# A change to a kernel

A Trainium2 kernel in raw Bass. Each change is traced through the code before it is run; then its result is given, and at the end why.

## The inputs

From the reference program:

~~~python
D_MODEL = 1024
BATCH = 1
SEQ = 256
DEPTH = 1
D_MIX = D_MODEL
D_LRU = D_MIX // 2
N_LRU_BLOCKS = 8
LRU_BLOCK = D_LRU // N_LRU_BLOCKS
CONV_WIDTH = 4
RG_C = 8.0
N_HEADS = 8
HEAD_DIM = (D_MIX - D_LRU) // N_HEADS
D_ATTN = N_HEADS * HEAD_DIM
ROT_DIM = HEAD_DIM // 4
ROPE_THETA = 500000.0
MOBA_BLOCK = 256
MOBA_TOPK = 3
Q_CHUNK = 8
MEM_LEN = 256
N_XHEADS = 4
XHEAD_DIM = D_MODEL // N_XHEADS
N_GROUPS = 4
EXPERTS_PER_GROUP = 8
N_EXPERTS = N_GROUPS * EXPERTS_PER_GROUP
EXPERT_TOPK = 2
D_FF_EXPERT = D_MODEL // 2
MOE_ROWS = 128
D_IN = 2 * D_LRU + 3 * D_ATTN
EPS = 1e-6
kernel_name = 'hymba_rglru_moba_hmoe_block'
~~~

The reference program's inputs, by name, type and shape:

~~~text
x: float32 [1, 256, 1024]
mem: float32 [1, 256, 1024]
norm_mix: float32 [1, 1024]
w_in: float32 [1, 1024, 2560]
conv_w: float32 [1, 4, 512]
conv_b: float32 [1, 512]
w_rg: float32 [1, 8, 64, 64]
b_rg: float32 [1, 512]
w_ig: float32 [1, 8, 64, 64]
b_ig: float32 [1, 512]
lru_lambda: float32 [1, 512]
norm_lru_out: float32 [1, 512]
norm_attn_out: float32 [1, 512]
w_out: float32 [1, 1024, 1024]
norm_cross: float32 [1, 1024]
norm_mem: float32 [1, 1024]
w_xq: float32 [1, 1024, 1024]
w_xkv: float32 [1, 1024, 2048]
w_xo: float32 [1, 1024, 1024]
norm_ffn: float32 [1, 1024]
w_router_group: float32 [1, 1024, 4]
b_router_group: float32 [1, 4]
w_router_expert: float32 [1, 1024, 32]
b_router_expert: float32 [1, 32]
w_gate_up: float32 [1, 32, 1024, 1024]
w_down: float32 [1, 32, 512, 1024]
norm_final: float32 [1024]
~~~

## The kernel

This version passes the check below. Parts that the changes do not touch are left out, as marked.

~~~python
from contextlib import ExitStack
import concourse.bass as bass
import numpy as np
from concourse import mybir
F32 = mybir.dt.float32
F32R = mybir.dt.float32r
I32 = mybir.dt.int32
ALU = mybir.AluOpType
ACT = mybir.ActivationFunctionType
AX = mybir.AxisListType
P = 128
D = 1024
S = 256
NH = S // P
KC = D // P
DL = 512
CT = DL // P
# ... lines 18 to 23 left out
GROUPS = 4
EXPERTS = 32
# ... lines 26 to 29 left out
UNITS = 12
SLOTS = 32
BATCH = P // SLOTS
BATCHES = EXPERTS // BATCH
# ... lines 34 to 36 left out
EXPERT_UNITS = [(11, 7, 8), (10, 6, 9), (1, 2, 0), (3, 4, 5)]
# ... lines 38 to 56 left out
N_ROUTES = GROUPS + EXPERTS
CONSTS = {}
for _name, _cols in (("ident", P), ("before", P), ("causal", S), ("ones", P), ("iota", EXPERTS),
# ... lines 60 to 62 left out
def constants():
    t = np.zeros((P, N_CONSTS), np.float32)
# ... lines 65 to 67 left out
    i = np.arange(P)
    put("ident", np.eye(P))
    put("before", i[:, None] < i[None, :])
    put("causal", np.where(np.arange(S)[None, :] - P <= i[:, None], 0.0, -BIG))
    put("ones", 1.0)
    put("iota", np.arange(EXPERTS)[None, :])
    rot = 2 * HALF_ROT
    inv_freq = np.float32(500000.0) ** (-np.arange(0, rot, 2, dtype=np.float32) / np.float32(rot))
    angle = np.arange(S, dtype=np.float32)[:, None] * inv_freq[None, :].astype(np.float32)
    for name, f in (("cos", np.cos), ("sin", np.sin)):
        put(name, f(angle).astype(np.float32).reshape(NH, P, HALF_ROT).transpose(1, 0, 2).reshape(P, -1))
    put("power", -0.5)
    return t
def lay_out_params(inputs):
    return np.concatenate([np.asarray(inputs[name]).reshape(n, P) for name, (_, n) in PARAMS.items()]).T
def lay_out_dense(inputs):
    def columns(name, a):
        return np.asarray(inputs[name])[0].reshape(KC, P, -1).transpose(1, 0, 2)[:, :, a:a + 512]
# ... lines 86 to 88 left out
    t = np.zeros((HALVES, P, HALF), np.float32)
    for m in range(HALVES):
# ... lines 91 to 93 left out
            block = columns("w_out", 512 * part)[:, row:row + CT, :]
        elif name in BY_COLUMNS:
            block = columns(*source[name])[:, :, 256 * part:256 * part + 256]
        else:
            block = columns(*source[name])[:, CT * part:CT * part + CT, :]
        t[m] = block.reshape(P, HALF)
# ... lines 100 to 106 stand in the diff
    router = np.concatenate([np.asarray(inputs["w_router_group"])[0], np.asarray(inputs["w_router_expert"])[0]], axis=1)
    bias = np.concatenate([np.asarray(inputs["b_router_group"]), np.asarray(inputs["b_router_expert"])], axis=1)
    blocks = np.zeros((P, 2, CT, P), np.float32)
    for n, name in enumerate(("w_rg", "w_ig")):
        w = np.asarray(inputs[name])[0]
        for b in range(w.shape[0]):
            r = HD * (b % 2)
            blocks[r:r + HD, n, b // 2, r:r + HD] = w[b]
    return np.concatenate([router.reshape(KC, P, N_ROUTES).transpose(1, 0, 2).reshape(P, -1),
                           np.broadcast_to(bias, (P, N_ROUTES)), blocks.reshape(P, -1)], axis=1)
# ... lines 117 to 136 left out
JOBS += [("Tf0", 1), ("Tf1", 1), ("route0", 1), ("route1", 1), ("Tf2", 1), ("Tf3", 1), ("rank", 1), ("over", 1)]
BANKS = 8
OVER = 384
ACC_BANKS = (0, 1, 2, 3)
LATE = {"xo0": 6, "xo1": 7, "xo2": 4, "xo3": 5, "Tf0": 6, "Tf1": 7, "Tf2": 4, "Tf3": 5,
        "route0": 6, "route1": 7, "rank": 5, "over": 6}
BANK_OF, FILLS, FREED_BEFORE, FREED_AFTER = {}, {}, {}, {}
_fills, _reads = [0] * BANKS, [0] * BANKS
for _n, (_name, _parts) in enumerate(JOBS):
# ... lines 146 to 151 left out
def block_kernel(nc, x, mem, dense, w_gate_up, w_down, norm_final, early, late, out):
    with ExitStack() as ctx:
        def sb(name, shape, dt=F32):
            return ctx.enter_context(nc.sbuf_tensor(name, shape, dt))[:]
        def sem(name):
            return ctx.enter_context(nc.semaphore(name))
        with (nc.sbuf_tensor("landing", [P, 2 * UNIT], F32) as landing,
              nc.sbuf_tensor("split_w", [P, 3 * UNIT], F32R) as split_w,
              nc.sbuf_tensor("split_act", [P, 2 * UNIT], F32R) as split_act,
              nc.sbuf_tensor("work", [P, 4 * UNIT], F32) as work):
# ... lines 162 to 168 stand in the diff
        small = sb("small", [P, 9 * P])
        take, gtake = (small[:, a:a + NH * P].rearrange("p (h e s) -> p h e s", h=NH, e=BATCH) for a in (0, 2 * P))
        ntake = sb("ntake", [P, NH, P])
        give = small[:, 4 * P:6 * P]
        th, hid, hidT = (small[:, a:a + P] for a in (6 * P, 7 * P, 8 * P))
        rankm_more = sb("rankm", [P, NH, EXPERTS + BATCH])
        rankm = rankm_more[:, :, 0:EXPERTS]
        gates = sb("gates", [P, NH, EXPERTS])
        stat = sb("stat", [P, 64])
        soft = sb("soft", [P, 64])
        lru = sb("lru", [P, 32])
        flag = sb("flag", [P, 1], I32)
        psum = ctx.enter_context(nc.psum_tensor("psum", [P, BANKS, 512], F32))[:]
        def unit(u):
            return ring[:, u * UNIT:(u + 1) * UNIT]
# ... lines 184 to 193 left out
        def bank(b):
            return psum[:, b, :]
        def pb(job):
            return bank(BANK_OF[job])
# ... lines 198 to 207 left out
        sqT = tiles(scratch(7, 1024, 2048), KC)
# ... lines 209 to 253 left out
        loaded = [[sem(f"loaded{u}_{side}") for side in range(2)] for u in range(UNITS)]
# ... lines 255 to 284 left out
        gu_used = sem("gu_used")
        gu_tanh, gu_half, hid_ready = sem("gu_tanh"), sem("gu_half"), sem("hid_ready")
        hid_turned, hidT_ready = sem("hid_turned"), sem("hidT_ready")
        y_done, y_act, y_dve = sem("y_done"), sem("y_act"), sem("y_dve")
        scattered = sem("scattered")
        ov_normed, ov_turned, ov_xT = sem("ov_normed"), sem("ov_turned"), sem("ov_xT")
        ov_loaded, ov_gu, ov_tanh, ov_half, ov_hid = (
# ... lines 292 to 304 stand in the diff
        ov_g = spare(10, 1024, 1)
        ov_gates = spare(10, 1088, NH * EXPERTS).rearrange("p (h e) -> p h e", h=NH)
        SS, MS, RS = 0, 16, 32
        SUB, FINAL = 8, 12
# ... lines 309 to 315 stand in the diff
            eng.wait_ge(freed[BANK_OF[job]], FREED_AFTER[job])
        def await_first_read(eng, job):
            eng.wait_ge(freed[BANK_OF[job]], FREED_BEFORE[job] + 1)
        def await_split(eng, m):
            by_pool = sum(n in POOL_LO for n in range(m + 1))
# ... lines 321 to 323 left out
        def await_half_used(eng, m):
            if LAST_JOB[m]:
                await_fill(eng, LAST_JOB[m])
# ... lines 327 to 330 left out
        def _(sp):
            def load_expert(e, j, part, sides=range(2)):
                u = EXPERT_UNITS[j][part]
                src = w_gate_up[e, part] if part < 2 else w_down[e]
                for side in sides:
                    sp.dma_start(unit(u)[:, HALF * side:HALF * side + HALF], src[side]).then_inc(loaded[u][side], 16)
            def load_half(m):
                if m >= RAW:
                    await_split(sp, m - RAW)
                sp.dma_start(raw(m, chunks_of(m)), half_source(m)).then_inc(raw_loaded[m % RAW], 16)
            for h in range(NH):
                sp.dma_start(res[:, h], x_in[:, h]).then_inc(x_loaded[h], 16)
            sp.dma_start(ctab, early).then_inc(early_loaded, 16)
            load_half(0)
            load_half(1)
            sp.dma_start(memraw, mem_in).then_inc(mem_loaded, 16)
            load_half(2)
            sp.dma_start(bd.rearrange("p c n -> p (c n)"), late[:, (KC + 1) * N_ROUTES:]).then_inc(bd_loaded, 16)
            load_half(3)
            sp.dma_start(latetab, late[:, 0:(KC + 1) * N_ROUTES]).then_inc(router_loaded, 16)
            sp.wait_ge(w_lo_first, 1)
            for m in range(4, HALVES):
                if m == UNIT_11_AT:
                    load_expert(0, 0, 0)
                if m == MIXER_DONE_AT:
                    await_fill(sp, "out7")
                    load_expert(0, 0, 1)
                    load_expert(0, 0, 2)
                load_half(m)
            await_split(sp, HALVES - 4)
            load_expert(2, 2, 0, (0,))
            await_fill(sp, "xs3")
            load_expert(1, 1, 0, (1,))
            for c in range(4):
                await_fill(sp, f"Txp{c}")
            load_expert(1, 1, 2, (1,))
            await_fill(sp, "xv3")
            load_expert(1, 1, 1)
            await_split(sp, HALVES - 3)
            load_expert(2, 2, 0, (1,))
            await_fill(sp, "xpv3")
            load_expert(1, 1, 0, (0,))
            load_expert(1, 1, 2, (0,))
            for side in range(2):
                await_split(sp, HALVES - 2 + side)
                load_expert(2, 2, 2, (side,))
            await_half_used(sp, HALVES - 3)
            load_expert(2, 2, 1)
            await_half_used(sp, HALVES - 2)
            load_expert(3, 3, 0)
# ... lines 381 to 400 stand in the diff
                        for side in range(2):
# ... lines 402 to 412 stand in the diff
        @block.tensor
        def _(pe):
            mm, tr = nc.tensor.matmul, nc.tensor.transpose
            def begin(job):
                if FREED_BEFORE[job]:
                    pe.wait_ge(freed[BANK_OF[job]], FREED_BEFORE[job])
                return pb(job)
# ... lines 420 to 429 left out
            def channels(m, job, src, turned=None):
                await_split(pe, m)
                w = slot(m, KC)
                b = begin(job)
                for c in range(2):
                    for k in range(KC):
                        if turned and c == 0 and k % 2 == 0:
                            await_read(pe, f"{turned}{k // 2}")
                        if m == 0 and c == 0 and k == CT:
                            pe.wait_ge(w_lo_first, 1)
                        for n, (a, t) in enumerate(((1, 0), (0, 1), (0, 0))):
                            i = mm(b[:, 256 * c:256 * c + 256], w[a][:, k, P * c:P * c + P], src[t][:, k, :],
                                   start=k == 0 and n == 0, stop=k == KC - 1 and n == 2)
                end(i, job)
            def tokens(m, jobs, src, k0, first=True, last=True, turned=None, halves=range(NH)):
                await_split(pe, m)
                w = slot(m, CT)
                for h in halves:
                    b = begin(jobs[h]) if first else pb(jobs[h])
                    for k in range(CT):
                        if turned and h == 0 and k % 2 == 0:
                            await_read(pe, f"{turned}{(k0 + k) // 2}")
                        for n, (t, a) in enumerate(((1, 0), (0, 1), (0, 0))):
                            i = mm(b, src[t][:, k0 + k, P * h:P * h + P], w[a][:, k, :],
# ... lines 454 to 486 left out
            for c in range(4):
                await_read(pe, f"Tqk{c}")
# ... lines 489 to 505 left out
            for c in range(4):
                await_read(pe, f"Tm{c}")
# ... lines 508 to 524 left out
            for c in range(6):
                await_read(pe, f"Tp{c}")
            for h in range(NH):
                await_read(pe, f"v{h}")
# ... lines 529 to 546 left out
            for c in range(2):
                await_read(pe, f"pv{c}")
            tokens(16, ["out2", "out3"], ys_, CT)
            tokens(17, ["out6", "out7"], ys_, CT)
            for c in range(4):
                await_read(pe, f"out{c}")
            turn("Th", res, (0, 1))
            tokens(18, ["xv0", "xv1"], ms_, 0, last=False)
            for c in range(4, 8):
                await_read(pe, f"out{c}")
# ... lines 557 to 561 left out
            for c in range(4):
                await_read(pe, f"xk{c}")
                await_read(pe, f"xq{c}")
# ... lines 565 to 585 left out
            for c in range(4):
                await_read(pe, f"Txp{c}")
            for n in range(XH):
                for h in range(NH):
                    await_read(pe, f"xv{2 * (n // 2) + h}")
# ... lines 591 to 596 left out
            def open_sum(cb):
                for h in range(NH):
                    b = ACC_BANKS[2 * h + cb]
                    pe.wait_ge(freed[b], READS_IN_A[b])
                    mm(bank(b), ident, res[:, h, 512 * cb:512 * cb + 512], start=True, stop=True,
                           skip_group_check=True)
            tokens_whole(26, ["xo0", "xo1"], ys_, "xpv")
            tokens(28, ["xo2", "xo3"], ys_, 0, last=False)
            for c in (0, 1):
                await_read(pe, f"xo{c}")
            turn("Tf", res, (0, 1))
            tokens(29, ["xo2", "xo3"], ys_, CT, first=False)
            def route(part):
                for h in range(NH):
                    if part == 0:
                        begin(f"route{h}")
                    for c in (2 * part, 2 * part + 1):
                        await_read(pe, f"Tf{c}")
# ... lines 615 to 621 left out
            for c in (2, 3):
                await_read(pe, f"xo{c}")
            turn("Tf", res, (2, 3))
            route(1)
# ... lines 626 to 629 left out
            mm(b[:, 0:EXPERTS], const("before"), picked[:, 0], start=True, stop=True)
            mm(b[:, EXPERTS:2 * EXPERTS], const("before"), picked[:, 1], start=True, stop=False)
            end(mm(b[:, EXPERTS:2 * EXPERTS], ones, picked[:, 0], start=False, stop=True), "rank")
            open_sum(1)
            GATHER, HY, GU = 4, 6, 7
            for h in range(NH):
                await_read(pe, f"route{h}")
            await_read(pe, "rank")
            pe.wait_ge(over_ready, 1)
            begin("over")
            end(mm(pb("over")[:, OVER:OVER + NH * EXPERTS], ones, rt(12).rearrange("p h e -> p (h e)"), start=True,
                   stop=True), "over")
            with pe.Fori(0, BATCHES) as g:
                pe.wait_ge(taken, g + 1)
                for part in range(2):
                    for k in range(CT):
                        for h in range(NH):
                            c = CT * part + k
                            i = mm(bank(GATHER + part)[:, P * k:P * k + P], res[:, h, P * c:P * c + P],
                                   ntake[:, h], start=h == 0, stop=h == NH - 1)
                    i.then_inc(gathered, 1)
                for j in range(BATCH):
                    n = BATCH * g + (j + 1)
                    half = bank(GU)[:, 256 * (j % 2):256 * (j % 2) + 256]
                    for part in range(2):
                        u = EXPERT_UNITS[j][part]
# ... lines 656 to 658 left out
                        for k in range(CT):
                            if k % 2 == 0:
                                pe.wait_ge(loaded[u][k // 2], 16 * g + 16)
                            for strip in range(BATCH):
                                i = mm(half[SLOTS * strip:SLOTS * strip + SLOTS],
                                       xg[:, CT * part + k, SLOTS * j:SLOTS * j + SLOTS],
                                       w[:, k, :, P * strip:P * strip + P],
                                       start=part == 0 and k == 0, stop=part == 1 and k == CT - 1,
                                       tile_position=(0, SLOTS * strip))
# ... lines 668 to 675 stand in the diff
                            i = tr(bank(HY)[:, P * h:P * h + P], gtake[:, h].rearrange("p e s -> p (e s)"), ident)
                        i.then_inc(turned, 1)
                        pe.wait_ge(give_ready, g + 1)
                    pe.wait_ge(hid_ready, n)
                    tr(bank(HY)[:, 256:256 + P], hid, ident).then_inc(hid_turned, 1)
# ... lines 681 to 701 stand in the diff
                pe.wait_ge(ov_normed, 1)
                for half in range(2):
                    for k in range(4):
                        for h in range(NH):
                            i = tr(bank(GATHER + k // 2 + 2 * half)[:, 256 * (k % 2) + P * h:256 * (k % 2) + P * h + P],
                                   res[:, h, P * (4 * half + k):P * (4 * half + k) + P], ident)
                i.then_inc(ov_turned, 1)
                pe.wait_ge(ov_xT, 1)
                mm(bank(GATHER)[0:1, 0:1], ident[0:1, 0:1], ident[0:1, 0:1], start=True, stop=True).then_inc(ov_added, 1)
                with pe.Fori(0, EXPERTS) as e:
                    pe.wait_ge(ov_loaded, 96 * e + 96)
                    for h in range(NH):
                        n = NH * e + (h + 1)
                        for c in range(2):
                            for k in range(KC):
                                i = mm(bank(GATHER + c), ov_x[:, k, P * h:P * h + P],
                                       ov_gu_w[k // CT][:, k % CT, 512 * c:512 * c + 512], start=k == 0, stop=k == KC - 1)
                        i.then_inc(ov_gu, 1)
                        pe.wait_ge(ov_hid, n)
                        for k in range(CT):
                            i = tr(bank(HY)[:, P * k:P * k + P], ov_h[:, P * k:P * k + P], ident)
                        i.then_inc(ov_hidT_done, 1)
                        pe.wait_ge(ov_hidT, n)
# ... lines 725 to 731 stand in the diff
                            i = mm(bank(ACC_BANKS[2 * h + c]), ident, ov_ysc[:, 512 * c:512 * c + 512], start=False,
                                   stop=True, skip_group_check=True)
                        i.then_inc(ov_added, 1)
        @block.scalar
        def _(act):
            steps = [0]
            def link(ins):
                steps[0] += 1
                ins.then_inc(act_step, 1)
                act.wait_ge(act_step, steps[0])
            def copy(dst, src, scale=1.0, bias=0.0):
                return nc.scalar.activation(dst, src, ACT.Identity, scale=scale, bias=bias)
            def release(ins, job):
                ins.then_inc(freed[BANK_OF[job]], 1)
            def split_hi(m):
# ... lines 747 to 749 left out
                copy(slot(m, chunks_of(m))[0], raw(m, chunks_of(m))).then_inc(w_hi, 1)
            def sum_squares(src, stage, halves=range(NH)):
                for h in halves:
                    col = SS + 2 * (stage - 1) + h
                    nc.scalar.activation(sq, src[:, h], ACT.Square, accum_out=stat[:, col:col + 1]
                                         ).then_inc(sumsq, 1)
                    act.wait_ge(sumsq, 2 * (stage - 1) + h + 1)
            def scale_half(stage, src, dst):
                act.wait_ge(rstd, stage)
                col = RS + 2 * (stage - 1) + 1
                copy(dst[:, 1], src[:, 1], stat[:, col:col + 1]).then_inc(normed_act, 1)
            def turned_hi(prefix, dst, gain, cs=range(4)):
                for c in cs:
                    await_fill(act, f"{prefix}{c}")
                    for k in range(2):
                        i = copy(dst[0][:, 2 * c + k], pb(f"{prefix}{c}")[:, 256 * k:256 * k + 256],
                                 param(gain, 2 * c + k))
                    release(i, f"{prefix}{c}")
            def plain(job, dst, c=2):
                await_fill(act, job)
                src = pb(job).rearrange("p (c t) -> p c t", c=c) if c else pb(job)
                release(copy(dst, src), job)
# ... lines 772 to 798 left out
            for n, (gate, dst) in enumerate((("rg", gate_r), ("ig", gate_i))):
                for c in range(2):
                    await_fill(act, f"{gate}{c}")
# ... lines 802 to 805 left out
            for c in range(2):
                await_read(act, f"rg{c}")
# ... lines 808 to 827 left out
            for h, p in enumerate((p0, p1)):
                act.wait_ge(smax, h + 1)
                for n in range(HEADS):
                    i = nc.scalar.activation(p[:, n], p[:, n], ACT.Exp, bias=soft[:, 8 * h + n:8 * h + n + 1],
                                             accum_out=soft[:, 16 + 8 * h + n:17 + 8 * h + n])
# ... lines 833 to 843 left out
            nc.scalar.activation(sqT[:, 0:CT], ylru, ACT.Square).then_inc(ylru_squared, 1)
# ... lines 845 to 850 left out
            for c in range(2):
                await_fill(act, f"pv{c}")
# ... lines 853 to 874 left out
            for h in range(NH):
                for c in range(2):
                    job = f"xs{2 * h + c}"
                    act.wait_ge(xmax, 2 * h + c + 1)
                    for k in range(2):
                        n = 2 * c + k
                        i = nc.scalar.activation(xp[:, h, n], pb(job)[:, 256 * k:256 * k + 256], ACT.Exp,
                                                 scale=soft[:, 48 + h:49 + h], bias=soft[:, 32 + 4 * h + n:33 + 4 * h + n],
                                                 accum_out=soft[:, 40 + 4 * h + n:41 + 4 * h + n])
                    release(i, job)
# ... lines 885 to 892 left out
            def turned_tokens(c):
                await_fill(act, f"Tf{c}")
                for k in range(2):
                    i = copy(xT[c // 2][:, 2 * (c % 2) + k], pb(f"Tf{c}")[:, 256 * k:256 * k + 256],
                             param("norm_ffn", 2 * c + k))
                release(i, f"Tf{c}")
            turned_tokens(0)
            for h in range(NH):
                await_read(act, f"xo{2 + h}")
                sum_squares(res, 4, (h,))
            turned_tokens(2)
            act.wait_ge(group_arg, 1)
# ... lines 905 to 911 stand in the diff
                    act.wait_ge(gu_used, 4 * BATCH * g + 4 * (j + 1))
                    nc.scalar.activation(th, bank(GU)[:, 256 * (j % 2):256 * (j % 2) + P], ACT.Tanh, scale=0.5
                                         ).then_inc(gu_tanh, 1)
                    if j == 0:
                        act.wait_ge(turned, g + 1)
# ... lines 917 to 927 stand in the diff
                with act.Fori(0, EXPERTS) as e:
                    for h in range(NH):
                        n = NH * e + (h + 1)
                        act.wait_ge(ov_gu, n)
                        nc.scalar.activation(ov_th, bank(4), ACT.Tanh, scale=0.5).then_inc(ov_tanh, 1)
# ... lines 933 to 943 stand in the diff
            pool.wait_ge(early_loaded, 16)
            def power(col, n, done):
                nc.gpsimd.tensor_tensor(stat[:, RS + col:RS + col + n], stat[:, MS + col:MS + col + n],
                                        const("power")[:, 0:n], ALU.pow).then_inc(done, 1)
            def split_lo(m):
# ... lines 949 to 951 left out
            for stage in (1, 2):
                pool.wait_ge(meansq, stage)
                power(2 * (stage - 1), 2, rstd)
                if stage == 1:
                    pool.wait_ge(w_hi, 1)
                    hi, lo = slot(0, KC)
                    nc.gpsimd.tensor_tensor(lo[:, CT:], raw(0, KC)[:, CT:], hi[:, CT:].bitcast(F32), ALU.subtract
# ... lines 959 to 963 left out
            for c in range(2):
                await_read(pool, f"gl{c}")
            nc.gpsimd.tensor_tensor(gate_r, gx, gx, ALU.mult).then_inc(pool_step, 1)
            pool.wait_ge(pool_step, 1)
            nc.gpsimd.tensor_scalar(gate_r, gate_r, GELU_CUBE, 1.0, ALU.mult, ALU.add).then_inc(pool_step, 1)
# ... lines 969 to 971 left out
            for part in range(2):
# ... lines 973 to 978 left out
                nc.gpsimd.tensor_tensor(sqT[:, t:t + 2], sqT[:, t:t + 2], sqT[:, t + 2:t + 4], ALU.add).then_inc(pool_step, 1)
                pool.wait_ge(pool_step, 3 + part)
                nc.gpsimd.tensor_tensor(sqT[:, t], sqT[:, t], sqT[:, t + 1], ALU.add).then_inc(squares_added, 1)
            await_read(pool, "ss")
# ... lines 983 to 987 left out
            over = rt(12)
            nc.gpsimd.tensor_scalar(over, rankm, float(SLOTS), None, ALU.is_ge).then_inc(over_ready, 1)
            for h in range(NH):
                pool.wait_ge(final_ms, h + 1)
                power(FINAL + h, 1, final_rstd)
        @block.vector
        def _(dve):
            steps = [0]
            V = nc.vector
            def link(ins):
                steps[0] += 1
                ins.then_inc(dve_step, 1)
                dve.wait_ge(dve_step, steps[0])
            def release(ins, job):
                ins.then_inc(freed[BANK_OF[job]], 1)
            def mean(col, n, width):
                return V.tensor_scalar(stat[:, MS + col:MS + col + n], stat[:, SS + col:SS + col + n],
                                       1.0 / width, EPS, ALU.mult, ALU.add)
# ... lines 1006 to 1009 left out
            def mean_squares(stage):
                dve.wait_ge(sumsq, 2 * stage)
                mean(2 * (stage - 1), 2, D).then_inc(meansq, 1)
            def scale_half(stage, src, dst):
                dve.wait_ge(rstd, stage)
                col = RS + 2 * (stage - 1)
                V.tensor_scalar(dst[:, 0], src[:, 0], stat[:, col:col + 1], None, ALU.mult).then_inc(normed_dve, 1)
# ... lines 1017 to 1025 left out
            def plain(job, dst, c=2):
                await_fill(dve, job)
# ... lines 1028 to 1033 left out
            V.tensor_tensor(lo[:, 0:CT], raw(0, KC)[:, 0:CT], hi[:, 0:CT].bitcast(F32), ALU.subtract).then_inc(w_lo, 1)
# ... lines 1035 to 1062 left out
            await_read(dve, "xl0")
            await_read(dve, "xl1")
# ... lines 1065 to 1081 left out
            for name in ("q", "k"):
                for h in range(NH):
                    await_read(dve, f"{name}{h}")
# ... lines 1085 to 1097 left out
            for c in range(2):
                await_read(dve, f"ig{c}")
# ... lines 1100 to 1111 left out
            for job, par in (("s0e", 0), ("s0o", 1)):
                await_fill(dve, job)
# ... lines 1114 to 1116 left out
            for job in ("s0e", "s0o"):
                await_read(dve, job)
            V.tensor_reduce(soft[:, 0:8], p0, AX.X, ALU.max, negate=True).then_inc(smax, 1)
            for c in range(4):
                await_fill(dve, f"s1{c}")
# ... lines 1122 to 1126 left out
            for c in range(4):
                await_read(dve, f"s1{c}")
            V.tensor_reduce(soft[:, 8:16], p1, AX.X, ALU.max, negate=True).then_inc(smax, 1)
# ... lines 1130 to 1161 left out
            await_fill(dve, "ss")
# ... lines 1163 to 1165 left out
            def add_out(cb, part):
                for h in range(NH):
                    job = f"out{4 * cb + 2 * part + h}"
                    await_fill(dve, job)
                    if part:
                        await_read(dve, f"out{4 * cb + h}")
                    o = res[:, h, 512 * cb:512 * cb + 512]
                    col = RS + SUB + 2 * part + h
# ... lines 1174 to 1187 left out
            V.tensor_scalar(soft[:, 48:50], stat[:, RS + 4:RS + 6], XHD ** -0.5, None, ALU.mult).then_inc(xscale, 1)
# ... lines 1189 to 1196 left out
            for h in range(NH):
                for c in range(2):
                    job, col = f"xs{2 * h + c}", 32 + 4 * h + 2 * c
                    await_fill(dve, job)
# ... lines 1201 to 1205 left out
            for h in range(NH):
                for c in range(2):
                    await_read(dve, f"xs{2 * h + c}")
# ... lines 1209 to 1221 left out
            def add_xo(cb):
                for h in range(NH):
                    job = f"xo{2 * cb + h}"
                    await_fill(dve, job)
                    o = res[:, h, 512 * cb:512 * cb + 512]
                    release(V.tensor_tensor(o, pb(job), o, ALU.add), job)
            def turned_tokens(c):
                await_fill(dve, f"Tf{c}")
# ... lines 1230 to 1240 left out
            for h in range(NH):
                await_fill(dve, f"route{h}")
                release(V.scalar_tensor_tensor(logit[:, h], pb(f"route{h}")[:, 0:N_ROUTES],
                                               stat[:, RS + 6 + h:RS + 7 + h], route_bias, ALU.mult, ALU.add), f"route{h}")
            for h in range(NH):
                await_read(dve, f"route{h}")
# ... lines 1247 to 1252 left out
            def first_of_max(*searches):
# ... lines 1254 to 1266 left out
                for stage in range(5):
                    for n, search in enumerate(searches):
# ... lines 1269 to 1273 left out
            g_best, g_index, g_sum = soft[:, 48:50], soft[:, 50:52], soft[:, 52:54]
            g_pick, g_cand, g_logit = rt(10, GROUPS), rt(11, GROUPS), logit[:, :, 0:GROUPS]
            best1, best2, index, less, e21, gate1 = (numbers(col) for col in (0, 8, 16, 24, 32, 40))
# ... lines 1277 to 1280 left out
            link(V.scalar_tensor_tensor(rt(5), rt(2), -BIG, logit[:, :, GROUPS:], ALU.mult, ALU.add))
            first_of_max((rest, best2, cand, index, pick2))
            V.tensor_tensor(less, best2, best1, ALU.subtract)
            link(V.tensor_tensor(picked, pick1, pick2, ALU.add))
            V.tensor_tensor(picked, picked, spread(g_pick, picked), ALU.mult).then_inc(chosen, 1)
            dve.wait_ge(chosen, 1)
            await_fill(dve, "rank")
            release(V.scalar_tensor_tensor(rankm, pb("rank")[:, 0:2 * EXPERTS].rearrange("p (h e) -> p h e", h=NH), 1.0,
                                           rt(4), ALU.add, ALU.mult), "rank")
            await_read(dve, "rank")
            V.tensor_scalar(rankm, rankm, -1.0, None, ALU.add).then_inc(rank_known, 1)
            dve.wait_ge(rank_known, 1)
            shape = [P, BATCH, SLOTS]
            def take_slots(first, n):
                for h in range(NH):
                    i = V.tensor_tensor(take[:, h], rankm_more[:, h, bass.ds(first, BATCH)].unsqueeze(2).to_broadcast(shape),
                                        iota[:, 0:SLOTS].unsqueeze(1).to_broadcast(shape), ALU.is_equal)
                i.then_inc(slots_found, 1)
                dve.wait_ge(slots_found, n)
                for h in range(NH):
                    i = V.tensor_scalar(ntake[:, h], take[:, h].rearrange("p e s -> p (e s)"),
                                        stat[:, RS + 6 + h:RS + 7 + h], None, ALU.mult)
# ... lines 1303 to 1305 left out
            link(V.tensor_reduce(g_sum, rt(9, GROUPS), AX.X, ALU.add))
            dve.wait_ge(expert_exp, 1)
            link(V.scalar_tensor_tensor(gate1, e21, 1.0, spread(g_sum, gate1), ALU.add, ALU.mult))
            link(V.reciprocal(gate1, gate1))
            link(V.tensor_tensor(gate1, gate1, g_pick, ALU.mult))
            link(V.tensor_tensor(e21, e21, gate1, ALU.mult))
# ... lines 1312 to 1317 stand in the diff
                    i = V.tensor_tensor(gtake[:, h], take[:, h],
                                        gates[:, h, bass.ds(BATCH * g, BATCH)].unsqueeze(2).to_broadcast(shape), ALU.mult)
                i.then_inc(gtaken, 1)
                for part in range(2):
                    dve.wait_ge(gathered, 2 * g + (1 + part))
                    V.tensor_tensor(xg[:, CT * part:CT * part + CT], bank(4 + part).rearrange("p (c n) -> p c n", c=CT),
# ... lines 1324 to 1326 left out
                take_slots(BATCH * g + BATCH, g + 2)
                for j in range(BATCH):
                    n = BATCH * g + (j + 1)
                    half = bank(7)[:, 256 * (j % 2):256 * (j % 2) + 256]
                    dve.wait_ge(gu_tanh, n)
# ... lines 1332 to 1350 stand in the diff
                V.tensor_scalar(ov_gates, rankm, float(SLOTS), None, ALU.is_ge).then_inc(ov_gate, 1)
                dve.wait_ge(ov_gate, 1)
                V.tensor_tensor(ov_gates, ov_gates, gates, ALU.mult).then_inc(ov_gate, 1)
                dve.wait_ge(ov_gate, 2)
                dve.wait_ge(ov_turned, 1)
                for k in range(KC):
                    i = V.tensor_scalar(ov_x[:, k], bank(4 + k // 2)[:, 256 * (k % 2):256 * (k % 2) + 256],
                                        param("norm_ffn", k), None, ALU.mult)
                i.then_inc(ov_xT, 1)
                with dve.Fori(0, EXPERTS) as e:
                    for h in range(NH):
                        n = NH * e + (h + 1)
                        dve.wait_ge(ov_tanh, n)
                        V.scalar_tensor_tensor(ov_th, ov_th, 1.0, bank(4), ALU.add, ALU.mult).then_inc(ov_half, 1)
                        dve.wait_ge(ov_half, n)
                        V.scalar_tensor_tensor(ov_h, ov_th, 0.5, bank(5), ALU.mult, ALU.mult).then_inc(ov_hid, 1)
                        V.tensor_copy(ov_g, ov_gates[:, h, bass.ds(e, 1)]).then_inc(ov_gate, 1)
                        dve.wait_ge(ov_gate, n + 2)
                        dve.wait_ge(ov_y, n)
                        V.tensor_scalar(ov_ysc.rearrange("p (c n) -> p c n", c=2), psum[:, 4:6, :], ov_g, None,
# ... lines 1371 to 1385 stand in the diff
    nc = bacc.Bacc("TRN2", target_bir_lowering=False, num_devices=1, dynamic_dma_scratch_size=1024)
    arrays = {f"in_{name}": np.ascontiguousarray(inputs[name]) for name in ["x", "mem"]}
    arrays["in_dense"] = lay_out_dense(inputs)
    arrays |= lay_out_experts(inputs)
    arrays["in_norm_final"] = np.ascontiguousarray(inputs["norm_final"])
    arrays["in_early"] = np.ascontiguousarray(np.concatenate([constants(), lay_out_params(inputs)], axis=1))
    arrays["in_late"] = np.ascontiguousarray(lay_out_late(inputs))
    args = [nc.dram_tensor(name, a.shape, F32, kind="ExternalInput").ap() for name, a in arrays.items()]
    args.append(nc.dram_tensor("out_0", (1, S, D), F32, kind="ExternalOutput").ap())
# ... lines 1395 to 1397 left out
~~~

## The check

Each version is built for the chip and then run in the instruction-level simulator with its race detector on. The run must end, and the outputs must be finite and agree with the reference within bounds. A version can fail by a data race, a semaphore race, a deadlock, NaN or inf, wrong values, a read of memory that it has not written, or a refusal by the build. The simulator fills memory that was never written with NaN and refuses most reads of bytes that still belong to an earlier tile. The race detector takes semaphore waits and drains, with what follows from them, as order. Queue order serves between TensorE's matmuls and transposes, except in the row-tile case below; on another engine it does not order a compute instruction's write after an earlier compute instruction's read, whatever the distance. It also counts as data races, when nothing orders them, two engines on one PSUM bank and 32-partition quadrant, reads included; two matmuls from different row tiles of one tiling mode into one bank and quadrant; and two Pool instructions in which different Q7 cores both read or both write the same 16 partitions, the cores being counted from each operand's start partition. A wait on an engine's compute instruction covers its earlier compute instructions. Most reads of SBUF or PSUM bytes last written under another tensor's name are refused, padding included.

## Change 1, to the kernel above

~~~diff
--- before.py
+++ after.py
@@ -100,7 +100,7 @@
     return t
 def lay_out_experts(inputs):
     gate_up = np.asarray(inputs["w_gate_up"])[0].reshape(EXPERTS, 2, 2, 2, P, 2 * FF).transpose(0, 1, 2, 4, 3, 5)
-    down = np.asarray(inputs["w_down"])[0].reshape(EXPERTS, 2, 2, P, D).transpose(0, 1, 3, 2, 4)
+    down = np.asarray(inputs["w_down"])[0].reshape(EXPERTS, CT, P, 2, 512).transpose(0, 3, 2, 1, 4)
     return {"in_w_gate_up": np.ascontiguousarray(gate_up).reshape(EXPERTS, 2, 2, P, HALF),
             "in_w_down": np.ascontiguousarray(down).reshape(EXPERTS, 2, P, HALF)}
 def lay_out_late(inputs):
@@ -162,7 +162,8 @@
             landing, split_w, split_act, work = landing[:], split_w[:], split_act[:], work[:]
         ring = sb("ring", [P, UNITS * UNIT])
         ctab = sb("ctab", [P, N_CONSTS + N_PARAMS])
-        latetab = sb("latetab", [P, (KC + 1) * N_ROUTES])
+        after_routing = sb("after_routing", [P, D])
+        latetab = after_routing[:, 0:(KC + 1) * N_ROUTES]
         res = sb("res", [P, NH, D])
         xg = sb("xg", [P, KC, P])
         ybuf = sb("ybuf", [P, D])
@@ -292,13 +293,14 @@
             sem("ov_loaded"), sem("ov_gu"), sem("ov_tanh"), sem("ov_half"), sem("ov_hid"))
         ov_hidT_done, ov_hidT, ov_y, ov_gate, ov_scaled, ov_added = (
             sem("ov_hidT_done"), sem("ov_hidT"), sem("ov_y"), sem("ov_gate"), sem("ov_scaled"), sem("ov_added"))
-        gain_loaded, final_sq, final_ms, final_rstd, final_out, stored = (
-            sem("gain_loaded"), sem("final_sq"), sem("final_ms"), sem("final_rstd"), sem("final_out"), sem("stored"))
-        gain_final = unit(EXPERT_UNITS[0][0])[:, 0:D]
+        gain_loaded, final_sq, final_ms, final_rstd, stored = (
+            sem("gain_loaded"), sem("final_sq"), sem("final_ms"), sem("final_rstd"), sem("stored"))
+        final_gain, final_act, final_dve = sem("final_gain"), sem("final_act"), sem("final_dve")
+        gain_final = after_routing
         fin = unit(EXPERT_UNITS[0][1])[:, 0:2048].rearrange("p (h n) -> p h n", h=NH)
         final_squares = unit(EXPERT_UNITS[0][1])[:, 2048:3072]
         ov_gu_w = [unit(u).rearrange("p (c n) -> p c n", c=CT) for u in (0, 1)]
-        ov_down_w = unit(2).rearrange("p (c n) -> p c n", c=CT)
+        ov_down_w = unit(2).rearrange("p (s c n) -> p s c n", s=2, c=CT)
         ov_x = tiles(spare(9, 0, 2048), KC)
         ov_th, ov_h, ov_ht = spare(9, 2048, 512), spare(9, 2560, 512), spare(9, 3072, 512)
         ov_ysc = spare(10, 0, 1024)
@@ -309,7 +311,7 @@
         def expert_gu(j, part):
             return unit(EXPERT_UNITS[j][part]).rearrange("p (c n) -> p c n", c=CT)
         def expert_down(j):
-            return unit(EXPERT_UNITS[j][2]).rearrange("p (c n) -> p c n", c=CT)
+            return unit(EXPERT_UNITS[j][2]).rearrange("p (s c n) -> p s c n", s=2, c=CT)
         def await_fill(eng, job):
             eng.wait_ge(filled[BANK_OF[job]], FILLS[job])
         def await_read(eng, job):
@@ -381,20 +383,22 @@
             await_half_used(sp, HALVES - 1)
             load_expert(3, 3, 1)
             load_expert(3, 3, 2)
+            for h in range(NH):
+                await_read(sp, f"route{h}")
+            sp.dma_start(gain_final, norm_final.partition_broadcast(P)).then_inc(gain_loaded, 16)
             with sp.Fori(1, BATCHES) as g:
                 for j in range(BATCH):
                     for part in range(2):
                         for side in range(2):
                             sp.wait_ge(gu_used, 4 * BATCH * g + (4 * (j - BATCH) + 2 * part + side + 1))
                             load_expert(BATCH * g + j, j, part, (side,))
-                    sp.wait_ge(y_done, BATCH * g + (j + 1 - BATCH))
-                    load_expert(BATCH * g + j, j, 2)
-            sp.wait_ge(gu_used, 4 * (EXPERTS - BATCH + 1))
-            sp.dma_start(gain_final, norm_final.partition_broadcast(P)).then_inc(gain_loaded, 16)
+                    for side in range(2):
+                        sp.wait_ge(y_done, 2 * BATCH * g + (2 * (j - BATCH) + side + 1))
+                        load_expert(BATCH * g + j, j, 2, (side,))
             await_read(sp, "over")
             over = sp.value_load(flag[0:1, 0:1])
             with sp.If(over > 0):
-                sp.wait_ge(scattered, NH * BATCHES)
+                sp.wait_ge(scattered, 2 * NH * BATCHES)
                 with sp.Fori(0, EXPERTS) as e:
                     sp.wait_ge(ov_added, NH * e + 1)
                     for part in range(2):
@@ -402,11 +406,11 @@
                             sp.dma_start(ov_gu_w[part][:, 2 * side:2 * side + 2].rearrange("p c n -> p (c n)"),
                                          w_gate_up[e, part, side]).then_inc(ov_loaded, 16)
                     for side in range(2):
-                        sp.dma_start(ov_down_w[:, 2 * side:2 * side + 2].rearrange("p c n -> p (c n)"),
+                        sp.dma_start(ov_down_w[:, side].rearrange("p c n -> p (c n)"),
                                      w_down[e, side]).then_inc(ov_loaded, 16)
             for h in range(NH):
-                for cb in range(2):
-                    sp.wait_ge(final_out, 2 * h + cb + 1)
+                for cb, done in enumerate((final_act, final_dve)):
+                    sp.wait_ge(done, h + 1)
                     sp.dma_start(out_d[:, h, 512 * cb:512 * cb + 512], fin[:, h, 512 * cb:512 * cb + 512]
                                  ).then_inc(stored, 16)
             sp.wait_ge(stored, 2 * 16 * NH)
@@ -668,8 +672,8 @@
                             if k % 2:
                                 i.then_inc(gu_used, 1)
                     if j:
-                        pe.wait_ge(y_act, n - 1)
-                        pe.wait_ge(y_dve, n - 1)
+                        pe.wait_ge(y_act, 2 * n - 2)
+                        pe.wait_ge(y_dve, 2 * n - 2)
                     else:
                         pe.wait_ge(gtaken, g + 1)
                         for h in range(NH):
@@ -681,21 +685,21 @@
                     u = EXPERT_UNITS[j][2]
                     w = expert_down(j)
                     pe.wait_ge(hidT_ready, n)
-                    for k in range(CT):
-                        if k % 2 == 0:
-                            pe.wait_ge(loaded[u][k // 2], 16 * g + 16)
-                        for strip in range(BATCH):
-                            i = mm(bank(HY)[SLOTS * strip:SLOTS * strip + SLOTS, 0:256],
-                                   hidT[:, SLOTS * k:SLOTS * k + SLOTS], w[:, k, 256 * strip:256 * strip + 256],
-                                   start=k == 0, stop=k == CT - 1, tile_position=(0, SLOTS * strip))
-                    i.then_inc(y_done, 1)
-                pe.wait_ge(y_act, BATCH * g + BATCH)
-                pe.wait_ge(y_dve, BATCH * g + BATCH)
-                for h in range(NH):
-                    for cb in range(2):
-                        i = mm(bank(ACC_BANKS[2 * h + cb]), give[:, P * h:P * h + P], ybuf[:, 512 * cb:512 * cb + 512],
-                               start=False, stop=True, skip_group_check=True)
-                    i.then_inc(scattered, 1)
+                    for side in range(2):
+                        pe.wait_ge(loaded[u][side], 16 * g + 16)
+                        for k in range(CT):
+                            for strip in range(BATCH):
+                                i = mm(bank((HY, GATHER)[side])[SLOTS * strip:SLOTS * strip + SLOTS, 0:P],
+                                       hidT[:, SLOTS * k:SLOTS * k + SLOTS], w[:, side, k, P * strip:P * strip + P],
+                                       start=k == 0, stop=k == CT - 1, tile_position=(0, SLOTS * strip))
+                        i.then_inc(y_done, 1)
+                        if j == BATCH - 1:
+                            pe.wait_ge(y_act, 2 * BATCH * g + (2 * BATCH + side - 1))
+                            pe.wait_ge(y_dve, 2 * BATCH * g + (2 * BATCH + side - 1))
+                            for h in range(NH):
+                                mm(bank(ACC_BANKS[2 * h + side]), give[:, P * h:P * h + P],
+                                   ybuf[:, 512 * side:512 * side + 512], start=False, stop=True, skip_group_check=True
+                                   ).then_inc(scattered, 1)
             await_read(pe, "over")
             over = pe.value_load(flag[0:1, 0:1])
             with pe.If(over > 0):
@@ -725,7 +729,7 @@
                         for c in range(2):
                             for k in range(CT):
                                 i = mm(bank(GATHER + c), ov_ht[:, P * k:P * k + P],
-                                       ov_down_w[:, k, 512 * c:512 * c + 512], start=k == 0, stop=k == CT - 1)
+                                       ov_down_w[:, c, k, :], start=k == 0, stop=k == CT - 1)
                         i.then_inc(ov_y, 1)
                         pe.wait_ge(ov_scaled, n)
                         for c in range(2):
@@ -905,7 +909,7 @@
             nc.scalar.activation(rt(9, GROUPS), rt(8, GROUPS), ACT.Exp).then_inc(group_exp, 1)
             act.wait_ge(chosen, 1)
             nc.scalar.activation(soft[:, 32:40], soft[:, 24:32], ACT.Exp).then_inc(expert_exp, 1)
-            GU, HY = 7, 6
+            GATHER, HY, GU = 4, 6, 7
             with act.Fori(0, BATCHES) as g:
                 for j in range(BATCH):
                     n = BATCH * g + (j + 1)
@@ -917,11 +921,13 @@
                         copy(give, bank(HY)[:, 0:S]).then_inc(give_ready, 1)
                     act.wait_ge(hid_turned, n)
                     copy(hidT, bank(HY)[:, 256:256 + P]).then_inc(hidT_ready, 1)
-                    act.wait_ge(y_done, n)
-                    for strip in range(2):
-                        r = slice(SLOTS * strip, SLOTS * strip + SLOTS)
-                        i = copy(ybuf[SLOTS * j:SLOTS * j + SLOTS, 256 * strip:256 * strip + 256], bank(HY)[r, 0:256])
-                    i.then_inc(y_act, 1)
+                    for side in range(2):
+                        act.wait_ge(y_done, 2 * n + (side - 1))
+                        for strip in range(2):
+                            r = slice(SLOTS * strip, SLOTS * strip + SLOTS)
+                            at = 512 * side + P * strip
+                            i = copy(ybuf[SLOTS * j:SLOTS * j + SLOTS, at:at + P], bank((HY, GATHER)[side])[r, 0:P])
+                        i.then_inc(y_act, 1)
             await_read(act, "over")
             over = act.value_load(flag[0:1, 0:1])
             with act.If(over > 0):
@@ -933,11 +939,17 @@
                         act.wait_ge(ov_hidT_done, n)
                         copy(ov_ht, bank(HY)).then_inc(ov_hidT, 1)
                 act.wait_ge(ov_added, NH * EXPERTS + 1)
-            for h in range(NH):
-                act.wait_ge(scattered, NH * (BATCHES - 1) + h + 1)
-                nc.scalar.activation(final_squares.rearrange("p (c n) -> p c n", c=2), psum[:, 2 * h:2 * h + 2, :], ACT.Square,
-                                     accum_out=stat[:, SS + FINAL + h:SS + FINAL + h + 1]).then_inc(final_sq, 1)
-                act.wait_ge(final_sq, h + 1)
+            for cb in range(2):
+                for h in range(NH):
+                    act.wait_ge(scattered, 2 * NH * (BATCHES - 1) + 2 * cb + h + 1)
+                    col = SS + FINAL + 2 * cb + h
+                    nc.scalar.activation(final_squares[:, 0:512], bank(ACC_BANKS[2 * h + cb]), ACT.Square,
+                                         accum_out=stat[:, col:col + 1]).then_inc(final_sq, 1)
+                    act.wait_ge(final_sq, 2 * cb + h + 1)
+            for h in range(NH):
+                act.wait_ge(final_gain, h + 1)
+                act.wait_ge(final_rstd, h + 1)
+                copy(fin[:, h, 0:512], fin[:, h, 0:512], stat[:, RS + FINAL + h:RS + FINAL + h + 1]).then_inc(final_act, 1)
         @block.gpsimd
         def _(pool):
             nc.gpsimd.memset(xlp[:, :, 0:CONV - 1], 0.0).then_inc(zeroed, 1)
@@ -1312,6 +1324,10 @@
             V.tensor_tensor(pick1, pick1, spread(gate1, pick1), ALU.mult)
             link(V.tensor_tensor(pick2, pick2, spread(e21, pick2), ALU.mult))
             link(V.tensor_tensor(by_group(gates), pick1, pick2, ALU.add))
+            await_fill(dve, "over")
+            link(V.tensor_reduce(soft[:, 0:1], pb("over")[:, OVER:OVER + NH * EXPERTS], AX.X, ALU.add))
+            release(V.tensor_copy(flag, soft[:, 0:1]), "over")
+            await_read(dve, "over")
             with dve.Fori(0, BATCHES) as g:
                 dve.wait_ge(taken, g + 1)
                 for h in range(NH):
@@ -1332,19 +1348,16 @@
                     V.scalar_tensor_tensor(th, th, 1.0, half[:, 0:P], ALU.add, ALU.mult).then_inc(gu_half, 1)
                     dve.wait_ge(gu_half, n)
                     V.scalar_tensor_tensor(hid, th, 0.5, half[:, P:2 * P], ALU.mult, ALU.mult).then_inc(hid_ready, 1)
-                    dve.wait_ge(y_done, n)
-                    for strip in range(2, 4):
-                        r = slice(SLOTS * strip, SLOTS * strip + SLOTS)
-                        i = V.tensor_copy(ybuf[SLOTS * j:SLOTS * j + SLOTS, 256 * strip:256 * strip + 256], bank(6)[r, 0:256])
-                    i.then_inc(y_dve, 1)
-            await_fill(dve, "over")
-            dve.wait_ge(y_act, EXPERTS)
-            link(V.tensor_reduce(soft[:, 0:1], pb("over")[:, OVER:OVER + NH * EXPERTS], AX.X, ALU.add))
-            release(V.tensor_copy(flag, soft[:, 0:1]), "over")
-            await_read(dve, "over")
+                    for side in range(2):
+                        dve.wait_ge(y_done, 2 * n + (side - 1))
+                        for strip in range(2, 4):
+                            r = slice(SLOTS * strip, SLOTS * strip + SLOTS)
+                            at = 512 * side + P * strip
+                            i = V.tensor_copy(ybuf[SLOTS * j:SLOTS * j + SLOTS, at:at + P], bank((6, 4)[side])[r, 0:P])
+                        i.then_inc(y_dve, 1)
             many = dve.value_load(flag[0:1, 0:1])
             with dve.If(many > 0):
-                dve.wait_ge(scattered, NH * BATCHES)
+                dve.wait_ge(scattered, 2 * NH * BATCHES)
                 for h in range(NH):
                     i = V.tensor_scalar(res[:, h], res[:, h], stat[:, RS + 6 + h:RS + 7 + h], None, ALU.mult)
                 i.then_inc(ov_normed, 1)
@@ -1371,15 +1384,25 @@
                                         ALU.mult).then_inc(ov_scaled, 1)
                 dve.wait_ge(ov_added, NH * EXPERTS + 1)
             dve.wait_ge(gain_loaded, 16)
-            for h in range(NH):
-                dve.wait_ge(final_sq, h + 1)
-                mean(FINAL + h, 1, D).then_inc(final_ms, 1)
+            def times_gain(h, cb):
+                n = slice(512 * cb, 512 * cb + 512)
+                return V.tensor_tensor(fin[:, h, n], bank(ACC_BANKS[2 * h + cb]), gain_final[:, n], ALU.mult)
+            for h in range(NH):
+                dve.wait_ge(scattered, 2 * NH * (BATCHES - 1) + h + 1)
+                times_gain(h, 0).then_inc(final_gain, 1)
+            dve.wait_ge(final_sq, 2)
+            link(mean(FINAL, NH, D))
+            for h in range(NH):
+                dve.wait_ge(final_sq, 3 + h)
+                col = MS + FINAL + h
+                V.scalar_tensor_tensor(stat[:, col:col + 1], stat[:, SS + FINAL + 2 + h:SS + FINAL + 3 + h], 1.0 / D,
+                                       stat[:, col:col + 1], ALU.mult, ALU.add).then_inc(final_ms, 1)
+                times_gain(h, 1).then_inc(final_gain, 1)
+            for h in range(NH):
+                dve.wait_ge(final_gain, NH + h + 1)
                 dve.wait_ge(final_rstd, h + 1)
-                for cb in range(2):
-                    n = slice(512 * cb, 512 * cb + 512)
-                    V.scalar_tensor_tensor(fin[:, h, n], bank(ACC_BANKS[2 * h + cb]),
-                                           stat[:, RS + FINAL + h:RS + FINAL + h + 1], gain_final[:, n],
-                                           ALU.mult, ALU.mult).then_inc(final_out, 1)
+                V.tensor_scalar(fin[:, h, 512:], fin[:, h, 512:], stat[:, RS + FINAL + h:RS + FINAL + h + 1], None,
+                                ALU.mult).then_inc(final_dve, 1)
 def kernel(**inputs):
     import concourse.bacc as bacc
     from concourse.bass_utils import run_bass_kernel_spmd
~~~

### Trace

1. The hunks in order.
- `lay_out_experts`: `down` becomes [e, side, p, k, 512]; `side` is now a column half.
- `after_routing` [P, 1024] holds `latetab` (324 columns) and later `gain_final`.
- Semaphores: `final_out` gives way to `final_gain`, `final_act`, `final_dve`. `ov_down_w` and `expert_down` are viewed as p, s, c, n.
- SP: the gain DMA moves ahead of the loop; down loads go per side on `y_done`; `scattered` wait becomes 32; stores wait on `final_act`, `final_dve`.
- PE: `y_act`/`y_dve` waits become 2n-2; down matmuls go to bank 6 (side 0) and bank 4 (side 1), columns 0:128; scatter is per side.
- ACT: `ybuf` copies per side; final Square per (cb, h); new scaling of `fin[:, h, 0:512]`.
- DVE: the "over" read moves ahead of the loop; copies per side; the final stage is rewritten with `times_gain`.

2. Layout. `w_down[e]` is [512, 1024], reshaped (CT=4, P, 2, 512) and transposed to (side, p, k, n). A unit holds 2·4·512 = 4096 values, two halves of 2048. `w[:, side, k, P*strip:P*strip+P]` covers output columns 512·side + 128·strip, and `at = 512 * side + P * strip` stores them there. `ov_down_w[:, c, k, :]` is the same 512 columns as the old slice. The indices agree.

3. Gain DMA into `after_routing`. Can it overwrite router weights still in use? SP first runs `await_read(sp, f"route{h}")` for both h. That release sits on the DVE instruction reading `route_bias`, which follows `await_fill` of the route matmuls. Both readers of the table are finished, and the bytes stay under one tensor name. The definitions of the views on `latetab` are left out. Growth is 700 floats, 2800 bytes per partition; the total cannot be formed.

4. `y_done` counts. PE increments twice per expert, so expert n, side s gives 2n-1+s. ACT and DVE wait `2 * n + (side - 1)`: n=1 gives 1, 2; n=32 gives 63, 64. SP waits 8g + 2(j-4) + side + 1: g=1, j=0 gives 1, 2; g=7, j=3 gives 55, 56, which is expert 28, the previous user of that unit. Each wait names the matmuls that read the half being reloaded.

5. `y_act`, `y_dve`. Each rises twice per expert. At j>0 PE waits 2n-2, both sides of expert n-1, before the `hid` transpose into bank 6 and the down matmuls. At j=3 it waits 8g+7+side: g=0 gives 7, 8; g=7 gives 63, 64, the totals. So each batch ends with all copies done, which covers the next gather into bank 4 and the j=0 transposes into bank 6. ACT reads strips 0 and 1, DVE strips 2 and 3: partitions 0–63 against 64–127, different quadrants.

6. Side 1 into bank 4. Does it overwrite gathered tokens? DVE copies `bank(4 + part)` into `xg` before its j loop, and PE's `wait_ge(hid_ready, n)` is on a later DVE instruction, which covers the earlier ones. At j < 3, while ACT and DVE read bank 6 for side 0, PE writes bank 4. The next PE write to bank 6 follows the waits of step 5.

7. `ybuf` and `give`. At g+1, j=0, ACT writes `ybuf` after `y_done`, which is incremented by matmuls later in the PE queue than the scatter of batch g. `give` is rewritten after `turned`, also a later PE instruction. Both waits cover the scatter's reads.

8. Moved "over" read on DVE. The fill needs `over_ready` from Pool, which depends on `rankm`, written earlier by DVE; the Pool waits are left out. PE's over matmul needs no DVE work past this point, so no cycle shows. It reads bank 6 columns 384:448. PE's first loop write to bank 6 waits `gtaken` ≥ 1, incremented by DVE after `await_read(dve, "over")`. ACT reads bank 6 only after `turned`. The dropped `y_act` wait is thus not needed.

9. `scattered`. Four increments per batch, in order (side 0, h 0), (0, 1), (1, 0), (1, 1); total 32 = 2·NH·BATCHES. In the last batch, 29 is bank 0, 30 is bank 2, 31 is bank 1, 32 is bank 3. ACT waits 28 + 2cb + h + 1 and reads `ACC_BANKS[2*h+cb]`: 29 → bank 0, 30 → bank 2, 31 → bank 1, 32 → bank 3. The mapping holds.

10. `fin` and `final_squares` in unit 7. Its readers are gate-up matmuls of j=0, earlier in the PE queue than the scatter, so `scattered` ≥ 29 covers them. ACT's Square writes are chained by `final_sq`.

11. First `times_gain` loop. DVE runs `dve.wait_ge(scattered, 2 * NH * (BATCHES - 1) + h + 1)` and then `times_gain(h, 0)`, which reads `bank(ACC_BANKS[2 * h + 0])`: h=0 waits 29 and reads bank 0; h=1 waits 30 and reads bank 2. ACT at cb=0 waits the same values, 29 and 30, and squares the same banks, all 128 partitions. Is one ordered after the other?
- DVE before the read: `gain_loaded`, `scattered`. Its first `final_sq` wait, `dve.wait_ge(final_sq, 2)`, comes after both reads.
- ACT before the Square: `scattered` and its own `final_sq`. Its `final_gain` wait comes after all four Squares.
- The old code had `dve.wait_ge(final_sq, h + 1)` ahead of every bank read; that wait is gone for cb=0.
- The overflow branch ends with `ov_added` waits on PE, on both engines; DVE's `ov_tanh` waits there cover only ACT instructions before the Square.
No semaphore links the two reads. The Trainium skill, "PSUM — Partial Sum Buffer", states that two engines on one bank and quadrant collide even when both only read, and the check counts that as a data race. ACT's read and DVE's read of bank 0 are unordered, and likewise bank 2.

12. Second loop. `times_gain(h, 1)` follows `dve.wait_ge(final_sq, 3 + h)`: 3 is the Square of bank 1, 4 that of bank 3. These reads come after ACT's.

13. Final statistics. Sums land in columns 12–15 of `stat`, below MS=16. `mean(FINAL, NH, D)` writes 28, 29 from 12, 13 with EPS; the next instruction adds columns 14, 15 over D after `link`. Pool writes 44, 45 after `final_ms`. `final_gain` runs 1, 2 (cb 0) then 3, 4 (cb 1); ACT waits h+1, DVE waits 3+h. All increments come from one engine in order. Stores wait on the engine that scaled each half. Operands: one PSUM input per DVE instruction, fp32 throughout.

14. Weighing. Counts, layout and the loop's banks close, and no deadlock shows. A space refusal from 2800 more bytes is possible but not shown. The fault of step 11 stands on every schedule, since no wait orders ScalarE's Square and VectorE's `times_gain(0, 0)` on bank 0. The run should reach the final stage and be stopped there by a data race on PSUM.

Verdict before the run: it fails with a data race (chance of passing: 4 in 100).

### Result

The version failed with a data race.

~~~text
PsumBankConflict: PSUM bank conflict (core 0): DVE READ(psum) and the earlier Activation READ(psum) both use PSUM bank 0, partitions 0-31, and nothing orders them: the earlier instruction is Activation instruction #351 and engine DVE is only synchronized with Activation instructions through #348.
Prior Instruction I-2810 : ACT Activation wait:S[scattered]>=29 out=[dt.float32@ring_set+30720:[[49152, 128], [1, 512]], dt.float32@stat_set+12:[[64, 128], [1, 1]]] in=[dt.float32@psum_set:[[4096, 128], [1, 512]], 0, 1, 0] func=ActivationFunctionType.Square  update:S[final_sq]++1
Current Instruction I-3494 : DVE TensorTensor wait:S[scattered]>=29 out=[dt.float32@ring_set+28672:[[49152, 128], [1, 512]]] in=[dt.float32@psum_set:[[4096, 128], [1, 512]], dt.float32@after_routing_set:[[1024, 128], [1, 512]]] op=AluOpType.mult  update:S[final_gain]++1
~~~

## Trying a fix

Step 11 found this fault: ACT's Square (I-2810) and DVE's `times_gain(0, 0)` (I-3494) both wait only `scattered` ≥ 29 and read bank 0. Bank 2 at 30 repeats it. DVE must wait for each Square's `final_sq`, as the cb=1 loop already does.

~~~diff
--- before.py
+++ after.py
@@ -1389,5 +1389,5 @@
                 return V.tensor_tensor(fin[:, h, n], bank(ACC_BANKS[2 * h + cb]), gain_final[:, n], ALU.mult)
             for h in range(NH):
-                dve.wait_ge(scattered, 2 * NH * (BATCHES - 1) + h + 1)
+                dve.wait_ge(final_sq, h + 1)
                 times_gain(h, 0).then_inc(final_gain, 1)
             dve.wait_ge(final_sq, 2)
~~~

Square h of cb=0 raises `final_sq` to h + 1, so bank 0 and then bank 2 are read by DVE only after ACT. That Square itself waited for `scattered`, so the scatter and the unit 7 readers stay covered. ACT reaches all four Squares before it waits for `final_gain`, so no cycle arises. The rest of the final stage, the scaling of `fin` and the stores, has not run to the end yet and could hide a second fault. Chance of passing: 91 in 100.

The patched version passed the check.

The run confirms that the patch closes both cb=0 pairs and that the check finds no second fault behind them; the patched version was not run on a chip. It cures the fault: each cb=0 gain product now starts after the Square of its own bank. Since ACT runs the Squares in order, the product on bank 2 also waits for the Square of bank 0, which the rule alone would not ask for. The cause's "wait only" is loose for DVE, which also passes `dve.wait_ge(gain_loaded, 16)`, though that orders nothing against ACT. The kept `dve.wait_ge(final_sq, 2)` is now redundant.

## Why change 1 failed

The deciding rule is in the check's terms and in the Trainium skill, "PSUM — Partial Sum Buffer": two engines on one bank and quadrant collide even when both only read. A shared wait on the producing matmul starts both readers and orders neither. The kernel before the change kept them apart with `dve.wait_ge(final_sq, h + 1)`.

A chip would likely be harmed (not run): that page measured overlapping ScalarE and VectorE reads of one bank and quadrant raising `PSUM_COLLISION`, with mostly wrong data read.

The trace in hindsight. Step 11 decided it, and the holding counts of step 9 fed it. Its second pair, bank 2, was not reported because the run stopped at bank 0; the patched version orders it with `final_sq` 2. The space doubt of steps 3 and 14 (700 floats, 2800 bytes) is settled, since the build went through. Step 3 rested on the left-out views of `latetab`, step 8 on the left-out Pool waits, and step 2 on unit and half sizes inferred rather than printed; the patched version keeps those lines, so the check accepts them.

To carry over. When a change replaces a wait on another reading engine with a wait on the producing matmul, list every ScalarE and VectorE read of that PSUM bank and quadrant and find the semaphore that orders them. Two engines' accesses to one bank and quadrant, reads included, are a race unless waits or drains order one after the other.
